# A change to a kernel

A Trainium2 kernel in raw Bass. Each change is traced through the code before it is run; then its result is given, and at the end why.

## The inputs

From the reference program:

~~~python
D_MODEL = 1024
BATCH = 1
SEQ = 256
DEPTH = 2
CHUNK = 64
Q_BLOCK = 128
N_MIXERS = 2
EPS = 1e-6
A_HEADS = 8
A_LAT = 128
IDX_HEADS = 8
IDX_DIM = 64
TOPK_MAX = 256
A_Q_COLS = A_HEADS * A_LAT
A_IN_COLS = A_Q_COLS + A_LAT + IDX_HEADS * IDX_DIM + IDX_DIM + IDX_HEADS
B_HEADS = D_MODEL // 256
B_DK = D_MODEL // B_HEADS
B_DV = 2 * B_DK
B_IN_COLS = 2 * D_MODEL + 2 * (B_HEADS * B_DV)
ROPE_BASE = 10000.0
D_FF = 2816
CONV_W = 3
N_A = (DEPTH + N_MIXERS - 1) // N_MIXERS
N_B = DEPTH // N_MIXERS
DEPTH_2 = 1
D_INNER = 2 * D_MODEL
SSD_HEAD_DIM = 64
SSD_HEADS = D_INNER // SSD_HEAD_DIM
SSD_GROUPS = 4
SSD_HEADS_PER_GROUP = SSD_HEADS // SSD_GROUPS
SSD_STATE = 128
CONV_WIDTH = 4
CHUNK_2 = 128
XBC_WIDTH = D_INNER + 2 * SSD_GROUPS * SSD_STATE
DT_MIN = 0.001
DT_MAX = 0.1
POOL_WINDOWS = (2, 4, 8, 16)
POOL_GROUPS = len(POOL_WINDOWS)
POOL_WIDTH = D_MODEL
POOL_GROUP_WIDTH = POOL_WIDTH // POOL_GROUPS
N_BRANCHES = 2
D_FF_2 = 4 * D_MODEL
N_MOD = 6
NORM_EPS = 1e-5
def setup_inputs(seed=0):
    out = dict(first_inputs(seed))
    for name, value in second_inputs(seed + 1).items():
        if name != "x":
            out[name + "_2"] = value
    return out
def setup_inputs(seed=0):
    import zlib
    import numpy as np
    out = dict(_drawn_inputs(seed))
    spreads = {}
    factors = {'a_q_g': 8.0,
     'a_k_g': 7.49,
     'b_out_g': 5.631,
     'f_conv_b': 4.674,
     'b_ada_2': 3.62,
     'norm_mix_w_2': 2.911,
     'conv_b_2': 36.677,
     'd_skip_2': 156.948,
     'ssd_norm_w_2': 5.224,
     'norm_mlp_w_2': 3.694}
    for name, (base, spread) in spreads.items():
        noise = np.random.default_rng([zlib.crc32(name.encode()), seed]).standard_normal(out[name].shape)
        drawn = base * np.exp(spread * noise) if base else spread * noise
        out[name] = __import__('jax').numpy.asarray(drawn.astype(out[name].dtype))
    for name, factor in factors.items():
        out[name] = (out[name] * factor).astype(out[name].dtype)
    return out
~~~

## The kernel

This version passes the check below. Parts that the changes do not touch are left out, as marked.

~~~python
from contextlib import ExitStack
import numpy as np
import concourse.bass as bass
from concourse import mybir
F32 = mybir.dt.float32
F32R = mybir.dt.float32r
BF16 = mybir.dt.bfloat16
ALU = mybir.AluOpType
ACT = mybir.ActivationFunctionType
AX = mybir.AxisListType
P = 128
SEQ, DM = 256, 1024
NT = DM // P
NB = SEQ // P
FF_PAIRS = 2816 // P
# ... lines 16 to 18 left out
GROUPS, GROUP_HEADS, SSD_HEADS, SSD_P = 4, 8, 32, 64
EPS_A, EPS_B = 1e-6, 1e-5
MASKED, TAKEN = -3.0e38, -3.3e38
SEEN = 384
# ... lines 23 to 31 left out
S_DT = S_FFN1 + 3 * FF_PAIRS
S_GRP = S_DT + 1
# ... lines 34 to 46 left out
COL, PARAMS = {}, 0
# ... lines 48 to 50 left out
_widths = [("ident", P), ("ones", P), ("halves", 2), ("dup", P), ("cos", SEQ), ("sin", SEQ), ("decay", HEADS_B * SEEN),
           ("admit", SEEN), ("tri", SEEN), ("ramp", 4 * 16)]
CC, CONSTS = {}, 0
for _name, _w in _widths:
    CC[_name] = CONSTS
    CONSTS += _w
def val(base, it=None, step=0):
# ... lines 58 to 60 left out
        self.eng, self.sem, self.n, self.it, self.per = eng, sem, 0, None, 0
# ... lines 62 to 66 left out
        self.it, self.per, self.start = it, per, self.n
    def leave(self, turns):
        assert self.n - self.start == self.per, (self.n - self.start, self.per)
        self.n, self.it, self.per = self.start + self.per * turns, None, 0
def build(nc, x, stream, ada, c_rows, params, consts, out):
    ctx = ExitStack()
    with ctx:
# ... lines 74 to 80 left out
        a_hi, a_lo = sb("a_hi", [P, NT, SEQ], F32R), sb("a_lo", [P, NT, SEQ], F32R)
# ... lines 82 to 91 left out
        par, con = sb("par", [P, PARAMS]), sb("con", [P, CONSTS])
# ... lines 93 to 100 left out
        arena = sb("arena", [P, ARENA])
        ps = ctx.enter_context(nc.psum_tensor("ps", [P, 8, 512], F32))
        top = [0]
        def area(*shape):
            n = int(np.prod(shape))
            piece = arena[:, top[0]:top[0] + n]
            top[0] += n
            assert top[0] <= ARENA, top[0]
            names = " ".join(f"d{i}" for i in range(len(shape)))
            if len(shape) == 1:
                return piece
            return piece.rearrange(f"p ({names}) -> p {names}", **{f"d{i}": s for i, s in enumerate(shape)})
        def const(name, n, rows=P, at=0):
            return con[0:rows, CC[name] + at:CC[name] + at + n]
        def pcol(name, at=0, rows=P, n=1):
            return par[0:rows, COL[name] + at:COL[name] + at + n]
        ident, ones = const("ident", P), const("ones", P)
# ... lines 118 to 123 left out
        a_hi_ready, a_ready = sem("a_hi_ready"), sem("a_ready")
# ... lines 125 to 140 left out
        def split_hi(act, s, it=None, ds=0):
# ... lines 142 to 145 left out
        def split_lo(dve, s, it=None, ds=0):
# ... lines 147 to 149 left out
        def slab_ready(pe, s, it=None, ds=0):
# ... lines 151 to 155 left out
        def slab_gemm(pe, s, o, hi, lo, it=None, ds=0, first=True, last=True, each=None):
            slab_ready(pe, s, it, ds)
            for k in range(NT):
                if each:
                    each(k)
                t = slice(k * P, (k + 1) * P)
                mm = mm3(pe, o, w_hi[:, s % RING, t], w_lo[:, s % RING, t], hi[:, k], lo[:, k],
                         first and k == 0, last and k == NT - 1)
            mm.then_inc(w_used, 1)
        def two_slabs(pe, s, outs, hi, lo, each):
            slab_ready(pe, s + 1)
            for k in range(NT):
                each(k)
                t = slice(k * P, (k + 1) * P)
                for i, o in enumerate(outs):
                    n = (s + i) % RING
                    mm = mm3(pe, o, w_hi[:, n, t], w_lo[:, n, t], hi[:, k], lo[:, k], k == 0, k == NT - 1)
                    if k == NT - 1:
                        mm.then_inc(w_used, 1)
        def both_slab(pe, s, bank, both, it=None, ds=0, first=True, last=True):
# ... lines 176 to 181 left out
        def down_slab(pe, s, hi, lo, first, last, it=None, ds=0):
# ... lines 183 to 226 left out
        def ready(s, base):
            def wait_on(pe):
                def each(k):
                    pe.wait_ge(s, base + k + 1)
                return each
            return wait_on
# ... lines 233 to 250 left out
        def row_root(act, r, sums, at, bank, n, eps, it=None):
            act.wait_ge(sums, at)
            act.activation(row_y, ps[:, bank, 0:SEQ], ACT.Abs_reciprocal_sqrt, bias=eps_cols[eps], scale=1.0 / n).then_inc(root_ready, 1)
        def row_inv(dve, step, r, bank, n, eps, o, done, it=None):
# ... lines 255 to 268 left out
        def vec_inv(dve, step, v, eps):
# ... lines 270 to 272 left out
            step(dve.tensor_scalar(diag[:, 0], ident, inv_tok[:, 0:1], None, ALU.mult))
            dve.tensor_scalar(diag[:, 1], ident, inv_tok[:, 1:2], None, ALU.mult).then_inc(diag_ready, 1)
        def act_prep_pair(act, v, j, g):
            for m in (2 * j, 2 * j + 1):
                if g:
                    act.wait_ge(res_ready, NT * v + m + 1)
                    act.activation(a_hi[:, m], res[:, m], ACT.Copy, scale=pcol(g, m)).then_inc(a_hi_ready, 1)
            act.wait_ge(res_ready, NT * v + 2 * j + 2)
            act.activation(sq[:, 2 * j:2 * j + 2], res[:, 2 * j:2 * j + 2], ACT.Square).then_inc(sq_ready, 2)
        def act_prep(act, v, m, g):
            act.wait_ge(res_ready, NT * v + m + 1)
            act.activation(a_hi[:, m], res[:, m], ACT.Copy, scale=pcol(g, m)).then_inc(a_hi_ready, 1)
# ... lines 285 to 288 left out
        def vec_prep(dve, v, m, g):
            dve.wait_ge(a_hi_ready, NT * v + m + 1)
            dve.scalar_tensor_tensor(out=a_lo[:, m], in0=res[:, m], scalar=pcol(g, m), in1=a_hi[:, m].bitcast(F32),
                                     op0=ALU.mult, op1=ALU.subtract).then_inc(a_ready, 1)
        def hi_ahead(act, s, it=None, ds=0):
            if s < SLABS:
                split_hi(act, s, it, ds)
        def lo_ahead(dve, s, it=None, ds=0):
            if s < SLABS:
                split_lo(dve, s, it, ds)
        def out_pe(pe, s0, two, hi, lo, taken, base, each=(None, None)):
            for m in range(NT):
# ... lines 301 to 303 left out
                if two:
                    slab_gemm(pe, s0 + 2 * m, o, hi, lo, last=False, each=None if m else each[0])
                    slab_gemm(pe, s0 + 2 * m + 1, o, hi[:, NT:2 * NT], lo[:, NT:2 * NT], first=False, each=None if m else each[1])
                else:
                    slab_gemm(pe, s0 + m, o, hi, lo, each=None if m else each[0])
# ... lines 309 to 343 left out
        def dot(dve, i, o, it=None, loads=0):
# ... lines 345 to 386 left out
        def attention_pe(pe):
# ... lines 388 to 393 left out
            for m in range(NT):
                if m in (0, 4):
                    pe.wait_ge(x_in if m == 0 else x_in_2, 16)
                for b in range(NB):
                    mm = pe.transpose(x_part(m)[:, b * P:(b + 1) * P], x_tok[:, b, m * P:(m + 1) * P], ident)
# ... lines 399 to 401 left out
            def operand(k):
                pe.wait_ge(a_ready, k + 1)
            def in_slab(n, each=None):
                slab_gemm(pe, n, ps[:, in_bank(n), 0:SEQ], a_hi, a_lo, each=each)
            def key_sums(n):
# ... lines 407 to 409 left out
                for b in range(NB):
# ... lines 411 to 413 left out
                    elif n == 1:
                        pe.matmul(ps[:, 6, 2 + b:3 + b], key_squares[0:IDX_DIM, 1, t], ones[0:IDX_DIM, 0:1], start=True, stop=True)
                        mm = pe.matmul(ps[:, 6, 32 + 8 * b:40 + 8 * b], kw_f[64:72, t], con[64:72, CC["ident"] + 64:CC["ident"] + 72],
# ... lines 417 to 457 left out
            for b in range(NB):
                mm = pe.transpose(ps[:, 2, b * P:(b + 1) * P], c_f[:, b * P:(b + 1) * P], ident)
# ... lines 460 to 487 left out
            def turn(h):
# ... lines 489 to 491 left out
                for c in range(3):
                    mm = pe.transpose(ps[:, 6, c * P:(c + 1) * P], prob[:, h % 2, c * P:(c + 1) * P], ident)
# ... lines 494 to 525 left out
        def attention_act(act):
# ... lines 527 to 531 left out
            def high(m):
                act.wait_ge(turned, m // 2 + 1)
                act.activation(a_hi[:, m], x_part(m), ACT.Copy, scale=pcol("mix_g0", m)).then_inc(a_hi_ready, 1)
# ... lines 535 to 550 left out
            def relu(n):
# ... lines 552 to 554 left out
                act.activation(rel[:, n % 2], ps[:, 4 + n % 2, :], ACT.Relu).then_inc(rel_ready, 1)
# ... lines 556 to 581 left out
            for b in range(NB):
                ins = act.activation(c_tok[:, b], ps[:, 2, b * P:(b + 1) * P], ACT.Copy, scale=inv_tok[:, b:b + 1])
# ... lines 584 to 605 left out
            def exps(h):
# ... lines 607 to 609 left out
                for b in range(NB):
                    act.activation(prob[:, h % 2, q_part[b]], logit[:, h % 2, q_part[b]], ACT.Exp, bias=low[:, h % 2, b:b + 1],
                                   scale=q_scale[:, b, h:h + 1], accum_out=mass[:, h % 2, b:b + 1]).then_inc(exp_ready, 1)
# ... lines 613 to 620 left out
            act.activation(table_probe[:, 2:3], ident[:, 0:1], ACT.Exp).then_inc(act_step, 1)
# ... lines 622 to 642 left out
        def attention_vec(dve, step):
# ... lines 644 to 646 left out
            def lower(m):
                dve.wait_ge(a_hi_ready, m // 2 * 2 + 2)
                dve.scalar_tensor_tensor(out=a_lo[:, m], in0=x_part(m), scalar=pcol("mix_g0", m), in1=a_hi[:, m].bitcast(F32),
                                         op0=ALU.mult, op1=ALU.subtract).then_inc(a_ready, 1)
# ... lines 651 to 673 left out
            for o, scale in ((inv_lat, 1.0 / LAT), (inv_idx, 1.0 / IDX_DIM), (inv_w, float((HEADS_A * IDX_DIM) ** -0.5))):
                ins = dve.scalar_tensor_tensor(out=o, in0=inv_tok[:, :], scalar=scale, in1=inv_tok[:, :], op0=ALU.mult, op1=ALU.mult)
# ... lines 676 to 683 left out
            for i in range(4):
                ins = dve.tensor_scalar(diag[:, i], ident, rs_root[:, i:i + 1], inv_tok[:, i % 2:i % 2 + 1], ALU.mult, ALU.mult)
# ... lines 686 to 802 left out
        def ffn_pe(pe, L, s0, v):
            def up_half(p, half, it=None, each=None):
                if p >= 2:
                    pe.wait_ge(f["up_out"], val(2 * FF_PAIRS * L + 2 * (p - 2) + half + 1, it, 2 * UNROLL))
                slab_gemm(pe, pair_at(s0, p) + half, ps[:, 6 - 2 * (p % 2) + half, 0:SEQ], a_hi, a_lo, it, 3 * UNROLL, each=each)
# ... lines 808 to 813 left out
            if L:
                up_half(0, 0, each=ready(a_ready, NT * v)(pe))
# ... lines 816 to 818 left out
            else:
                two_slabs(pe, s0, [ps[:, 6 + half, 0:SEQ] for half in range(2)], a_hi, a_lo, ready(a_ready, NT * v)(pe))
# ... lines 821 to 835 left out
        def ffn_act(act, L, s0, v, next_gain):
# ... lines 837 to 839 left out
            def tap(p, half, it=None):
# ... lines 841 to 843 left out
                act.activation(conv[:, p % 2, half], up[:, p % 2, half], ACT.Identity, bias=prm(p, 6 + half, it),
                               scale=prm(p, 3 * half + 2, it)).then_inc(f["tap"], 1)
# ... lines 846 to 853 left out
            def pair(p, it=None):
# ... lines 855 to 859 left out
                if p == 0:
                    norm_root(act, v, EPS_A)
                    act.activation(table_probe[:, 5 + L:6 + L], ident[:, 0:1], ACT.Silu).then_inc(act_step, 1)
# ... lines 863 to 1003 left out
        def retention_pe(pe):
            def v_slab(s, i, it):
                slab_ready(pe, s, it, HEAD)
                for kk in range(2):
                    k = 2 * i + kk
                    w = slice(kk * 512, (kk + 1) * 512)
                    for b in range(NB):
                        t = slice(b * P, (b + 1) * P)
                        mm = mm3(pe, ps[:, 4 + b, :], a_hi[:, k, t], a_lo[:, k, t], w_hi[:, s % RING, w], w_lo[:, s % RING, w],
# ... lines 1013 to 1033 left out
            def head(h, it=None):
                for j in range(12):
# ... lines 1036 to 1042 left out
                    elif h == 0 and j == 0:
                        two_slabs(pe, own, [ps[:, i, 0:SEQ] for i in range(2)], a_hi, a_lo, ready(a_ready, 2 * NT)(pe))
                    elif h or j > 1:
                        slab_gemm(pe, own, ps[:, j % 4, 0:SEQ], a_hi, a_lo, it, HEAD)
# ... lines 1047 to 1059 left out
            def tile_of(n):
                def each(k):
                    pe.wait_ge(y_operand, n + k + 1)
                return each
            out_pe(pe, S_BOUT, True, b_hi, b_lo, res_ready, 3 * NT, (tile_of(0), tile_of(NT)))
        def retention_act(act):
            def head(h, it=None):
# ... lines 1067 to 1069 left out
                for j in range(12):
# ... lines 1071 to 1074 left out
                    if j == 7:
                        act.wait_ge(w_used, val(s + 1, it, HEAD))
                        for b in range(NB):
                            act.activation(v_tok[:, b], ps[:, 4 + b, :], ACT.Copy, scale=inv_tok[:, b:b + 1]).then_inc(v_ready, 1)
# ... lines 1079 to 1094 left out
        def retention_vec(dve, step):
# ... lines 1096 to 1104 left out
            def head(h, it=None):
# ... lines 1106 to 1112 left out
                for j in range(12):
# ... lines 1114 to 1126 left out
                    if j == 7:
                        dve.wait_ge(qk_ready, per_head(1, 1, h, it))
                        dve.tensor_tensor(decayed, ps[:, 7, 0:SEEN], const("decay", SEEN) if it is None else con[:, bass.ds(it * SEEN + CC["decay"] + SEEN * h, SEEN)],
# ... lines 1130 to 1169 left out
        mlp_shift = mod[:, MOD[5][1]:MOD[5][1] + NT].unsqueeze(2).broadcast_to((P, NT, 2))
        def mix_shift(m):
            return mod[:, m:m + 1]
        def mod_act(act):
            def gain(m):
                act.wait_ge(res_ready, NT * 4 + m + 1)
                act.activation(gained[:, m], res[:, m], ACT.Copy, scale=eff_scale[:, 0, m:m + 1]).then_inc(gained_ready, 1)
# ... lines 1177 to 1182 left out
            for m in range(NT):
                act.wait_ge(scaled_ready, m + 1)
                act.activation(a_hi[:, m], gained[:, m], ACT.Identity, bias=mix_shift(m)).then_inc(a_hi_ready, 1)
        def mod_vec(dve, step):
# ... lines 1187 to 1193 left out
            def scale(m):
                dve.wait_ge(gained_ready, m + 1)
                dve.tensor_tensor(gained[:, m], gained[:, m], inv[:, :], ALU.mult).then_inc(scaled_ready, 1)
            def low(m):
                dve.wait_ge(a_hi_ready, NT * 4 + m + 1)
                dve.scalar_tensor_tensor(out=a_lo[:, m], in0=gained[:, m], scalar=mix_shift(m), in1=a_hi[:, m].bitcast(F32),
                                         op0=ALU.add, op1=ALU.subtract).then_inc(a_ready, 1)
            scale(0)
            scale(1)
            for m in range(NT):
                if m + 2 < NT:
                    scale(m + 2)
                low(m)
        GRP = 12
        top[0] = 0
        u_f = area(NT, SEQ)
        cv = area(6, SEQ)
        z_s = area(4, SEQ)
        inv_s = area(SEQ)
        tail = top[0]
        x_tok2 = area(NB, 512)
        y_seen = area(4 * SEQ + 2 * SEEN)
        y_f = y_seen[:, 0:4 * SEQ].rearrange("p (a t) -> p a t", a=4)
        seen = [y_seen[:, c:c + SEEN] for c in (4 * SEQ, 4 * SEQ + SEEN, 0, SEEN)]
        cum_rows = nc.dram_tensor("cum_rows", (GROUPS, GROUP_HEADS * SEQ), F32, kind="Internal").ap()
        cum_all = c_hi.bitcast(F32)
        cb = area(SEEN)
        cum = area(SEQ)
        dt_tok, cum_tok = area(NB, SSD_HEADS), area(NB, SSD_HEADS)
# ... lines 1223 to 1229 stand in the diff
        gates = area(2 * NT, SEQ)
        top[0] = 0
        merged = area(2, SEQ)
        part, low_part = area(2, 2, SEQ), area(2, 2, SEQ)
        assert top[0] <= tail
        win = [cv[:, 0:2], cv[:, 2:4]]
        dt_x_ready, dt_e_ready, decay_a, dt_ready = sem("dt_x_ready"), sem("dt_e_ready"), sem("decay_a"), sem("dt_ready")
        tap_done, conv_done, act_done, z_done, u_done = (sem(n) for n in ("tap_done", "conv_done", "act_done", "z_done", "u_done"))
        cb_ready, cb_masked, own_ready, own_copied = sem("cb_ready"), sem("cb_masked"), sem("own_ready"), sem("own_copied")
        x_turned, x_tok_ready = sem("x_turned"), sem("x_tok_ready")
        rows_stored, rows_landed, first_gaps, gap_ready, exp_done, seen_ready, y_done = (
            sem(n) for n in ("rows_stored", "rows_landed", "first_gaps", "gap_ready", "exp_done", "seen_ready", "y_done"))
        yz_ready, ysq_ready, ysum_ready, inv_s_ready = (sem(n) for n in ("yz_ready", "ysq_ready", "ysum_ready", "inv_s_ready"))
        z_silu, yn_ready, yhi_ready, yssd_ready = sem("z_silu"), sem("yn_ready"), sem("yhi_ready"), sem("yssd_ready")
        gate_ready, pooled_ready, pooled_hi, pooled_operand = (sem(n) for n in ("gate_ready", "pooled_ready", "pooled_hi", "pooled_operand"))
        pw_ready, pw_hi, pw_operand = sem("pw_ready"), sem("pw_hi"), sem("pw_operand")
        parts_ready, merged_ready, merged_hi, merged_operand = (sem(n) for n in ("parts_ready", "merged_ready", "merged_hi", "merged_operand"))
        low_parts, parts_gated = sem("low_parts"), sem("parts_gated")
        POOL_AT = (1, 4, 6, 9)
        def gate_at(m):
            return S_GATE + m + (2 if m >= GATES_FIRST else 0)
        def in_group(n, per, g, it):
            return val(n + per * g, it, per)
# ... lines 1253 to 1259 stand in the diff
                elif 2 <= j < 4 and g:
                    pe.wait_ge(u_done, in_group(j - 1, 2, g - 1, it))
                elif 4 <= j < 10:
                    pe.wait_ge(conv_done, in_group(j - 3, 6, g, it))
                elif j >= 10:
                    pe.wait_ge(z_done, in_group(j - 9, 4, g, it))
                slab_gemm(pe, S_GRP + GRP * g + j, ps[:, j % 4, 0:SEQ], a_hi, a_lo, it, GRP)
            def tail_sums(g, it):
                pe.wait_ge(sq_added, in_group(ADDED_SSD + 2, 2, g, it))
                pe.matmul(ps[:, 5, 0:SEQ], ones, sq[:, 0], start=True, stop=True).then_inc(ysum_ready, 1)
            def group(g, it=None):
                def products():
                    if g:
                        pe.wait_ge(yz_ready, in_group(1, 1, g - 1, it))
                    else:
                        pe.wait_ge(dt_x_ready, 1)
                    pe.wait_ge(act_done, in_group(2, 6, g, it))
                    for b in range(NB):
                        mm = pe.matmul(ps[:, 4, b * SEQ:b * SEQ + SEQ - b * P], cv[:, 0, b * P:(b + 1) * P], cv[:, 1, b * P:SEQ],
                                       start=True, stop=True)
                    mm.then_inc(cb_ready, 1)
                def turn_steps():
                    pe.wait_ge(dt_x_ready, 1)
                    for b in range(NB):
                        mm = pe.matmul(ps[:, 5, SSD_HEADS * b:SSD_HEADS * (b + 1)], dt_x[0:SSD_HEADS, b * P:(b + 1) * P],
                                       con[0:SSD_HEADS, CC["ident"]:CC["ident"] + SSD_HEADS], start=True, stop=True)
                    mm.then_inc(own_ready, 1)
                def running():
                    pe.wait_ge(dt_x_ready, 3)
                    pe.matmul(ps[0:SSD_HEADS, 5, SEQ:2 * SEQ], dt_tok[:, 0], steps, start=True, stop=False)
                    pe.matmul(ps[0:SSD_HEADS, 5, SEQ + P:2 * SEQ], dt_tok[:, 1], steps[:, 0:P], start=False, stop=True).then_inc(own_ready, 1)
# ... lines 1291 to 1298 stand in the diff
                    if g:
                        pe.wait_ge(inv_s_ready, in_group(1, 1, g - 1, it))
                    else:
                        pe.wait_ge(own_copied, 1)
                    for b in range(NB):
                        for t in range(4):
                            mm = pe.transpose(ps[:, 5 + b, t * P:(t + 1) * P], cv[:, 2 + t, b * P:(b + 1) * P], ident)
                        mm.then_inc(x_turned, 1)
                def head_pair(q):
                    pe.wait_ge(seen_ready, in_group(2 * q + 2, 8, g, it))
                    if q == 0:
                        pe.wait_ge(x_tok_ready, in_group(2, 2, g, it))
                    if q == 2:
                        pe.wait_ge(cb_masked, in_group(1, 1, g, it))
                    pair = (2 * q, 2 * q + 1)
                    o = [ps[SSD_P * i:SSD_P * (i + 1), 7 if q < 2 else 4, (q % 2) * SEQ:(q % 2 + 1) * SEQ] for i in range(2)]
                    for i, j in enumerate(pair):
                        pe.matmul(o[i], x_tok2[:, 0, j * SSD_P:(j + 1) * SSD_P], seen[j % 4][:, 0:SEQ], start=True, stop=False)
                    for i, j in enumerate(pair):
# ... lines 1318 to 1324 stand in the diff
                        products()
                    if j == 0 and not g:
                        turn_steps()
                    if j == 3 and not g:
                        running()
                    if j == 4 and not g:
                        own()
                    if j == 6:
                        turn()
                    if j >= 8:
                        head_pair(j - 8)
            group(0)
            with pe.Fori(0, GROUPS - 1) as it:
                group(1, it)
            def pools():
                pe.wait_ge(pooled_operand, GROUPS)
                pe.wait_ge(yssd_ready, GROUPS)
                for a in range(2):
                    s = S_POOL + a
                    slab_ready(pe, s)
                    for n in range(4):
                        for k in range(2):
                            t = slice((2 * n + k) * P, (2 * n + k + 1) * P)
                            i = 4 * a + 2 * (n // 2) + k
                            mm = mm3(pe, ps[:, 4 + 2 * a + n // 2, (n % 2) * SEQ:(n % 2 + 1) * SEQ], w_hi[:, s % RING, t], w_lo[:, s % RING, t],
                                     c_hi[:, i], c_lo[:, i], k == 0, k == 1)
                    mm.then_inc(w_used, 1)
            for m in range(2 * NT):
# ... lines 1353 to 1360 left out
                slab_gemm(pe, gate_at(m), ps[:, m % 4, 0:SEQ], a_hi, a_lo)
# ... lines 1362 to 1366 left out
            def merge_tile(m, it=None):
# ... lines 1368 to 1373 left out
                else:
                    slab_gemm(pe, s, ps[:, bank, 0:SEQ], b_hi, b_lo, last=False)
                    slab_gemm(pe, s + 1, ps[:, bank, 0:SEQ], b_hi[:, NT:2 * NT], b_lo[:, NT:2 * NT], first=False)
                    slab_gemm(pe, s + 2, ps[:, bank + 1, 0:SEQ], c_hi, c_lo)
# ... lines 1378 to 1382 left out
            out_pe(pe, S_WOUT, False, a_hi, a_lo, res_ready, 5 * NT, (ready(merged_operand, 0)(pe),))
        def ssd_act(act):
            mod_act(act)
            act.activation(c_hi_wide[:, :, SEQ:SEQ + 2], mlp_shift, ACT.Copy).then_inc(shift_hi, 1)
            hi_ahead(act, S_DT + 4)
            act.activation(neg_a[0:SSD_HEADS, :], pcol("a_log", 0, SSD_HEADS), ACT.Exp).then_inc(decay_a, 1)
            def tail(j, g, it):
                if j == 1:
                    act.wait_ge(yz_ready, in_group(1, 1, g, it))
                    act.activation(sq[:, 0:4], z_s, ACT.Square).then_inc(ysq_ready, 1)
                if j == 3:
                    row_root(act, RS_SSD + g, ysum_ready, in_group(1, 1, g, it), 5, 512, EPS_B, it)
                if j == 6:
                    act.wait_ge(yn_ready, in_group(1, 1, g, it))
                    o = slice(4 * g, 4 * g + 4) if it is None else bass.ds(it * 4 + 4 * g, 4)
                    act.activation(b_hi[:, o], y_f, ACT.Copy).then_inc(yhi_ready, 1)
            def group(g, it=None):
                def prm(t, j):
                    c = COL["grp"] + 38 * g + 5 * t + j
                    return par[:, c:c + 1] if it is None else par[:, bass.ds(it * 38 + c, 1)]
                def used(j):
                    act.wait_ge(w_used, val(S_GRP + GRP * g + j + 1, it, GRP))
                def silu(j):
                    act.wait_ge(conv_done, in_group(j + 1, 6, g, it))
                    act.activation(cv[:, j], cv[:, j], ACT.Silu).then_inc(act_done, 1)
                def gaps(k):
                    for b in range(NB):
# ... lines 1410 to 1417 stand in the diff
                    else:
# ... lines 1419 to 1432 stand in the diff
                    act.wait_ge(z_done, in_group(4, 4, g, it))
                    act.activation(z_s, z_s, ACT.Silu).then_inc(z_silu, 1)
                for j in range(GRP):
                    if g and j != 6:
                        tail(j, g - 1, it)
# ... lines 1438 to 1446 stand in the diff
                        gate_silu()
                    used(j)
                    if j < 6:
                        act.activation(cv[:, j], ps[:, j % 4, 0:SEQ], ACT.Identity, bias=prm(j, 4), scale=prm(j, 3)).then_inc(tap_done, 1)
                        if j == 0 and not g:
                            act.wait_ge(dt_x_ready, 2)
                            act.activation(dt_e, dt_e, ACT.Exp, scale=-1.0).then_inc(dt_e_ready, 1)
                    elif j < 10:
                        act.activation(z_s[:, j - 6], ps[:, j % 4, 0:SEQ], ACT.Copy).then_inc(z_done, 1)
                    else:
                        o = u_f[:, 2 * g + j - 10] if it is None else u_f[:, bass.ds(it * 2 + 2 * g + j - 10, 1)].rearrange("p a t -> p (a t)")
                        act.activation(o, ps[:, j % 4, 0:SEQ], ACT.Copy).then_inc(u_done, 1)
                    if 1 <= j < 6:
                        silu(j - 1)
            group(0)
            with act.Fori(0, GROUPS - 1) as it:
                group(1, it)
            def pools():
                for a in range(2):
                    hi_ahead(act, S_POOL + a + 4)
                    act.wait_ge(w_used, S_POOL + a + 1)
                    for n in range(4):
                        act.activation(sq[:, 4 * a + n], ps[:, 4 + 2 * a + n // 2, (n % 2) * SEQ:(n % 2 + 1) * SEQ], ACT.Copy,
                                       scale=pcol("pool_scale", 4 * a + n)).then_inc(pw_ready, 1)
                    act.wait_ge(pw_ready, 4 * a + 4)
                    act.activation(c_hi[:, 4 * a:4 * a + 4], sq[:, 4 * a:4 * a + 4], ACT.Copy).then_inc(pw_hi, 1)
            for m in range(2 * NT):
                if m == GATES_FIRST:
                    pools()
                tail(m, GROUPS - 1, None)
# ... lines 1477 to 1483 left out
                    act.wait_ge(pooled_ready, g + 1)
                    act.activation(c_hi[:, 2 * g:2 * g + 2], win_of(g), ACT.Copy).then_inc(pooled_hi, 1)
            def merge_tile(m, it=None):
                for n in range(3):
                    split_hi(act, S_MERGE + 3 * m + n + 4, it, 6)
                if m < NT - 1:
                    act.wait_ge(w_used, val(S_MERGE + 3 * m + 3, it, 6))
                    for n in range(2):
                        ins = act.activation(low_part[:, m % 2, n], ps[:, 2 * (m % 2) + n, SEQ:2 * SEQ], ACT.Copy)
                    ins.then_inc(low_parts, 1)
                act.wait_ge(merged_ready, val(m + 1, it, 2))
                o = a_hi[:, m] if it is None else a_hi[:, bass.ds(it * 2 + m, 1)].rearrange("p a t -> p (a t)")
                act.activation(o, merged[:, m % 2], ACT.Copy).then_inc(merged_hi, 1)
            with act.Fori(0, NT // 2 - 1) as it:
                for m in range(2):
                    merge_tile(m, it)
            for m in range(NT - 2, NT):
                merge_tile(m)
            load_root_table(act, 5)
            for m in range(NT):
                hi_ahead(act, S_WOUT + m + 4)
                act.wait_ge(res_ready, NT * 5 + m + 1)
                act.activation(c_hi[:, m], res[:, m], ACT.Copy, scale=eff_scale[:, 1, m:m + 1]).then_inc(a_hi_ready, 1)
                square(act, 5, m)
        def win_of(g):
# ... lines 1509 to 1514 stand in the diff
            lo_ahead(dve, S_DT + 3)
            h = slice(0, SSD_HEADS)
            dve.wait_ge(w_used, S_DT + 1)
            dve.tensor_scalar(dt_x[h], ps[h, 4, 0:SEQ], pcol("dt_bias", 0, SSD_HEADS), None, ALU.add).then_inc(dt_x_ready, 1)
            def steps_by_token():
                dve.wait_ge(own_ready, 1)
                step(dve.tensor_copy(dt_s, ps[:, 5, 0:2 * SSD_HEADS]))
                dve.scalar_tensor_tensor(out=dt_e, in0=dt_s, scalar=-1.0, in1=dt_s, op0=ALU.mult, op1=ALU.max).then_inc(dt_x_ready, 1)
            def softplus():
                dt = dt_tok.rearrange("p b h -> p (b h)")
                dve.wait_ge(dt_e_ready, 1)
                step(dve.tensor_scalar(dt_z, dt_e, 2.0, None, ALU.add))
                step(dve.reciprocal(dt_z, dt_z))
                step(dve.tensor_tensor(dt_z, dt_z, dt_e, ALU.mult))
                step(dve.tensor_tensor(dt_e, dt_z, dt_z, ALU.mult))
                step(dve.tensor_scalar(dt, dt_e, 1.0 / 15, None, ALU.mult))
                for n in range(13, 1, -2):
                    step(dve.scalar_tensor_tensor(out=dt, in0=dt, scalar=1.0 / n, in1=dt_e, op0=ALU.add, op1=ALU.mult))
                step(dve.scalar_tensor_tensor(out=dt, in0=dt, scalar=1.0, in1=dt_z, op0=ALU.add, op1=ALU.mult))
                step(dve.tensor_scalar(dt, dt, 2.0, None, ALU.mult))
                dve.scalar_tensor_tensor(out=dt, in0=dt_s, scalar=0.0, in1=dt, op0=ALU.max, op1=ALU.add).then_inc(dt_x_ready, 1)
            def rows():
                dve.wait_ge(own_ready, 2)
                dve.wait_ge(decay_a, 1)
                dve.tensor_scalar(cum[h, :], ps[h, 5, SEQ:2 * SEQ], neg_a[h, 0:1], -1.0, ALU.mult, ALU.mult).then_inc(dt_ready, 1)
# ... lines 1540 to 1542 left out
            def skip(t, g, it):
                dve.wait_ge(y_done, in_group(4 * (t // 2) + 4, 8, g, it))
                step(dve.scalar_tensor_tensor(out=cv[:, 2 + t], in0=cv[:, 2 + t], scalar=prm(30 + t, g, it),
                                              in1=ps[:, 4 if t // 2 else 7, (t % 2) * SEQ:(t % 2 + 1) * SEQ], op0=ALU.mult, op1=ALU.add))
            def tail(j, g, it):
                if j == 0:
                    skip(2, g, it)
                    skip(3, g, it)
                    dve.wait_ge(z_silu, in_group(1, 1, g, it))
                    dve.tensor_tensor(z_s, cv[:, 2:6], z_s, ALU.mult).then_inc(yz_ready, 1)
                if j == 2:
                    dve.wait_ge(ysq_ready, in_group(1, 1, g, it))
                    add_four(dve, ADDED_SSD + 2 * g, 2, it)
                if j == 3:
                    row_inv(dve, step, RS_SSD + g, 5, 512, EPS_B, inv_s, inv_s_ready, it)
                if j == 6:
                    dve.wait_ge(inv_s_ready, in_group(1, 1, g, it))
                    for t in range(4):
                        ins = dve.scalar_tensor_tensor(out=y_f[:, t], in0=z_s[:, t], scalar=prm(34 + t, g, it), in1=inv_s,
                                                       op0=ALU.mult, op1=ALU.mult)
                    ins.then_inc(yn_ready, 1)
                if j == 7:
                    dve.wait_ge(yhi_ready, in_group(1, 1, g, it))
                    o = slice(4 * g, 4 * g + 4) if it is None else bass.ds(it * 4 + 4 * g, 4)
                    dve.tensor_tensor(b_lo[:, o], y_f, b_hi[:, o].bitcast(F32), ALU.subtract).then_inc(yssd_ready, 1)
            def group(g, it=None):
                def heads_of(c, n=1):
                    return slice(c, c + n) if it is None else bass.ds(it * GROUP_HEADS + GROUP_HEADS * g + c, n)
                def gaps(k):
                    if k == 2:
                        dve.wait_ge(rows_landed, in_group(16, 16, g, it))
                    if k == 2 and g:
                        dve.wait_ge(yssd_ready, in_group(1, 1, g - 1, it))
                    if k >= 4:
                        dve.wait_ge(y_done, in_group(k - 3, 8, g, it))
                    for b in range(NB):
                        c = slice(0, SEQ) if b == 0 else slice(SEQ, SEEN)
                        dve.tensor_scalar(seen[k % 4][:, c], cum_all[:, k, b * P:SEQ], cum_tok[:, b, heads_of(k)], 0.0,
                                          ALU.subtract, ALU.min).then_inc(gap_ready, 1)
                def weighted(k0):
                    for k in (k0, k0 + 1):
                        dve.wait_ge(exp_done, in_group(k + 1, 8, g, it))
                        dve.tensor_tensor(seen[k % 4], seen[k % 4], cb, ALU.mult).then_inc(seen_ready, 1)
                for j in range(GRP):
                    if g and j != 7:
# ... lines 1588 to 1593 stand in the diff
                            ins = dve.scalar_tensor_tensor(out=cv[:, j, n:SEQ], in0=ps[:, j % 4, 0:SEQ - n], scalar=prm(5 * j + 3 - n, g, it),
                                                           in1=cv[:, j, n:SEQ], op0=ALU.mult, op1=ALU.add)
# ... lines 1596 to 1612 stand in the diff
                                              ps[:, 5 + b, :].rearrange("p (h d) -> p h d", h=GROUP_HEADS),
                                              dt_tok[:, b, heads_of(0, GROUP_HEADS)].unsqueeze(2).broadcast_to((P, GROUP_HEADS, SSD_P)), ALU.mult).then_inc(x_tok_ready, 1)
                    if g and j == 7:
                        tail(j, g - 1, it)
                    if j > 8:
                        weighted(2 * (j - 8))
                    if j in (9, 10):
                        gaps(2 * (j - 7))
                        gaps(2 * (j - 7) + 1)
                    if j >= 7:
                        split_lo(dve, S_GRP + GRP * g + j + 3, it, GRP)
                    if j == 7:
                        weighted(0)
                        gaps(2)
                        gaps(3)
                    if j == 11:
                        skip(0, g, it)
                        skip(1, g, it)
                        split_lo(dve, S_GRP + GRP * g + j + 4, it, GRP)
            group(0)
            with dve.Fori(0, GROUPS - 1) as it:
                step.enter(it, 18)
                group(1, it)
            step.leave(GROUPS - 1)
            dve.wait_ge(u_done, 2 * GROUPS)
# ... lines 1638 to 1670 left out
            for m in range(2 * NT):
                if m == GATES_FIRST:
                    pools()
                tail(m, GROUPS - 1, None)
# ... lines 1675 to 1680 left out
            def merge_tile(m, it=None):
# ... lines 1682 to 1701 left out
                lo, hi = (x[:, m] if it is None else x[:, bass.ds(it * 2 + m, 1)].rearrange("p a t -> p (a t)") for x in (a_lo, a_hi.bitcast(F32)))
# ... lines 1703 to 1710 left out
            def lower(m):
                dve.wait_ge(a_hi_ready, NT * 5 + m + 1)
                dve.scalar_tensor_tensor(out=c_lo[:, m], in0=res[:, m], scalar=eff_scale[:, 1, m:m + 1], in1=c_hi[:, m].bitcast(F32),
                                         op0=ALU.mult, op1=ALU.subtract).then_inc(a_ready, 1)
# ... lines 1715 to 1744 left out
        def mlp_pe(pe):
            def up_tile(n, it=None, each=None):
                slab_gemm(pe, up_at(n), ps[:, 4 + n % 3, 0:SEQ + 2], c_hi_wide, c_lo_wide, it, 6, each=each)
# ... lines 1748 to 1762 left out
            def turn_res(r):
                b, half = r // 2, r % 2
                for m in range(4):
                    mm = pe.transpose(ps[:, r, m * P:(m + 1) * P], res[:, 4 * half + m, b * P:(b + 1) * P], ident)
# ... lines 1767 to 1769 left out
            up_tile(0, each=ready(a_ready, 5 * NT)(pe))
# ... lines 1771 to 1795 left out
        def mlp_act(act):
            def relu_of(n, it=None):
# ... lines 1798 to 1800 left out
                act.activation(relu[:, n % 3], up_m[:, n % 3], ACT.Relu, bias=up_shift[:, n % 3:n % 3 + 1]).then_inc(relu_ready, 1)
# ... lines 1802 to 1830 left out
            for b in range(NB):
# ... lines 1832 to 1836 left out
                act.activation(result[:, b, 0:512], result[:, b, 0:512], ACT.Copy, scale=inv_end[:, b:b + 1]).then_inc(half_0_ready, 1)
        def mlp_vec(dve, step):
# ... lines 1839 to 1869 left out
            dve.wait_ge(rows_landed, ROWS_LANDED + 32)
# ... lines 1871 to 1896 left out
        def _(sp):
            sp.dma_start(con[:, 0:P], consts[:, 0:P]).then_inc(small_in, 16)
# ... lines 1899 to 1924 left out
            sp.dma_start(con[:, P:CC["cos"]], consts[:, P:CC["cos"]]).then_inc(ones_in, 16)
            load_range(2, RING)
            load_range(RING, RING + 2)
            sp.dma_start(const("admit", SEEN), consts[:, CC["admit"]:CC["tri"]]).then_inc(admit_in, 16)
            load_range(RING + 2, S_AOUT)
            sp.dma_start(con[:, CC["cos"]:CC["admit"]], consts[:, CC["cos"]:CC["admit"]]).then_inc(tables_in, 16)
            sp.dma_start(con[:, CC["tri"]:CONSTS], consts[:, CC["tri"]:CONSTS]).then_inc(tables_in, 16)
# ... lines 1932 to 1964 left out
        def _(pool):
            ada_loads(pool)
            pool.wait_ge(dt_ready, 1)
            pool.dma_start(cum_rows.rearrange("g (h t) -> (g h) t", t=SEQ), cum[0:SSD_HEADS, :]).then_inc(rows_stored, 16)
            pool.wait_ge(rows_stored, 16)
            for g in range(GROUPS):
                if g:
                    pool.wait_ge(first_gaps, 4 * g)
                    pool.wait_ge(gap_ready, 12 * g)
                pool.dma_start(cum_all, cum_rows[g:g + 1].rearrange("a (h t) -> a h t", t=SEQ).broadcast_to((P, GROUP_HEADS, SEQ))).then_inc(rows_landed, 16)
# ... lines 1975 to 1979 left out
            pool.dma_start(gate_row, row_cols[0:1].broadcast_to((P, DM))).then_inc(rows_landed, 16)
            pool.dma_start(final_row, row_cols[1:2].broadcast_to((P, DM))).then_inc(rows_landed, 16)
# ... lines 1982 to 2000 left out
def _stream(a):
# ... lines 2002 to 2022 left out
    out.append(_tiles(np.concatenate([dt, np.zeros((DM, P - SSD_HEADS), dt.dtype)], axis=1)))
# ... lines 2024 to 2044 left out
def _params(a):
    cols = np.zeros((P, PARAMS), np.float32)
    def put(name, rows, at=0):
        rows = np.asarray(rows)
        cols[:rows.shape[-1], COL[name] + at:COL[name] + at + rows.shape[0]] = rows.T
# ... lines 2050 to 2076 left out
def _consts():
    c = np.zeros((P, CONSTS), np.float32)
    i, t = np.arange(P), np.arange(SEQ)
    def put(name, x):
        c[:x.shape[0], CC[name]:CC[name] + x.shape[1]] = x
    put("ident", np.eye(P))
# ... lines 2083 to 2091 left out
    for h in range(HEADS_B):
        d = np.where(gap >= 0, np.exp(np.maximum(gap, 0) * log_gamma[h]), 0.0) * 256.0 ** -0.5
        c[:, CC["decay"] + SEEN * h:CC["decay"] + SEEN * (h + 1)] = d
# ... lines 2095 to 2100 left out
    for g in range(4):
        win = 2 ** (g + 1)
        c[:, CC["ramp"] + 16 * g:CC["ramp"] + 16 * (g + 1)] = win / np.minimum(np.arange(16) + 1, win)
    return c
_OUT = (1, SEQ, DM)
def kernel(**inputs):
# ... lines 2107 to 2109 left out
    arrays = {"x": a["x"][0], "stream": _stream(a),
              "ada": np.ascontiguousarray(a["w_ada_2"][0].T).reshape(ADA_TILES, P, DM),
              "c_rows": np.broadcast_to(a["c_2"], (P, DM)).copy(), "params": _params(a), "consts": _consts()}
# ... lines 2113 to 2118 left out
~~~

## The check

Each version is built for the chip and then run in the instruction-level simulator with its race detector on. The run must end, and the outputs must be finite and agree with the reference within bounds. A version can fail by a data race, a semaphore race, a deadlock, NaN or inf, wrong values, a read of memory that it has not written, or a refusal by the build. The simulator fills memory that was never written with NaN and refuses most reads of bytes that still belong to an earlier tile.

## Change 1, to the kernel above

~~~diff
--- before.py
+++ after.py
@@ -1223,7 +1223,7 @@
         neg_a = area(1)
         end = top[0]
         top[0] = tail + 2 * 512
-        dt_x, steps = area(SEQ), area(SEQ)
+        dt_x, steps, head_row = area(SEQ), area(SEQ), area(2, P)
         dt_s, dt_e, dt_z = (area(2 * SSD_HEADS) for _ in range(3))
         assert top[0] <= tail + 1024 + 4 * SEQ
         top[0] = tail
@@ -1253,7 +1253,7 @@
         def ssd_pe(pe):
             for k in range(NT):
                 sum_squares(pe, 4, k)
-            slab_gemm(pe, S_DT, ps[:, 4, 0:SEQ], a_hi, a_lo, each=ready(a_ready, 4 * NT)(pe))
+            two_slabs(pe, S_DT, [ps[:, 4, 0:SEQ], ps[:, 0, 0:SEQ]], a_hi, a_lo, ready(a_ready, 4 * NT)(pe))
             def slab(j, g, it):
                 if j < 2 and g:
                     pe.wait_ge(z_done, in_group(j + 3, 4, g - 1, it))
@@ -1291,8 +1291,10 @@
                 def own():
                     pe.wait_ge(dt_ready, 1)
                     for b in range(NB):
-                        mm = pe.matmul(ps[:, 5, SSD_HEADS * (2 + b):SSD_HEADS * (3 + b)], cum[0:SSD_HEADS, b * P:(b + 1) * P],
-                                       con[0:SSD_HEADS, CC["ident"]:CC["ident"] + SSD_HEADS], start=True, stop=True)
+                        pe.matmul(ps[:, 5, SSD_HEADS * (2 + b):SSD_HEADS * (3 + b)], cum[0:SSD_HEADS, b * P:(b + 1) * P],
+                                  con[0:SSD_HEADS, CC["ident"]:CC["ident"] + SSD_HEADS], start=True, stop=True)
+                    for k in range(2):
+                        mm = pe.matmul(ps[:, 7, k * SEQ:(k + 1) * SEQ], head_row[0:SSD_HEADS, k], cum[0:SSD_HEADS, :], start=True, stop=True)
                     mm.then_inc(own_ready, 1)
                 def turn():
                     pe.wait_ge(act_done, in_group(6, 6, g, it))
@@ -1318,7 +1320,8 @@
                         pe.matmul(o[i][:, P:SEQ], x_tok2[:, 1, j * SSD_P:(j + 1) * SSD_P], seen[j % 4][:, SEQ:SEEN],
                                   start=False, stop=True).then_inc(y_done, 1)
                 for j in range(GRP):
-                    slab(j, g, it)
+                    if j or g:
+                        slab(j, g, it)
                     if j == 2 and g:
                         tail_sums(g - 1, it)
                     if j == 4:
@@ -1410,8 +1413,8 @@
                         c = slice(0, SEQ) if b == 0 else slice(SEQ, SEEN)
                         h = GROUP_HEADS * g + k
                         h = slice(h, h + 1) if it is None else bass.ds(it * GROUP_HEADS + h, 1)
-                        act.activation(seen[k % 4][:, c], cum_all[:, k, b * P:SEQ], ACT.Relu, bias=cum_tok[:, b, h],
-                                       scale=-1.0).then_inc(first_gaps, 1)
+                        row = cum_all[:, k, b * P:SEQ] if g else ps[:, 7, k * SEQ + b * P:(k + 1) * SEQ]
+                        act.activation(seen[k % 4][:, c], row, ACT.Relu, bias=cum_tok[:, b, h], scale=-1.0).then_inc(first_gaps, 1)
                 def exps(k):
                     if k < 2:
                         act.wait_ge(first_gaps, in_group(2 * k + 2, 4, g, it))
@@ -1419,14 +1422,13 @@
                         act.wait_ge(gap_ready, in_group(2 * k - 2, 12, g, it))
                     act.activation(seen[k % 4], seen[k % 4], ACT.Exp, scale=-1.0 if k < 2 else 1.0).then_inc(exp_done, 1)
                 def first_distances():
-                    act.wait_ge(rows_landed, in_group(16, 16, g, it))
-                    if not g:
+                    if g:
+                        act.wait_ge(rows_landed, in_group(16, 16, g, it))
+                    else:
                         act.wait_ge(own_copied, 1)
                     gaps(0)
                     gaps(1)
                 def decays(k):
-                    if k == 0 and not g:
-                        first_distances()
                     exps(k)
                     exps(k + 1)
                 def gate_silu():
@@ -1438,9 +1440,10 @@
                     split_hi(act, S_GRP + GRP * g + j + 4, it, GRP)
                     if j == 6:
                         silu(5)
-                    if g and j == 6:
+                    if j == 6:
                         first_distances()
-                        tail(j, g - 1, it)
+                        if g:
+                            tail(j, g - 1, it)
                     if 7 <= j < 11:
                         decays(2 * (j - 7))
                     if j == 10:
@@ -1509,6 +1512,7 @@
             return win[g % 2]
         def ssd_vec(dve, step):
             dve.tensor_scalar(steps, const("tri", SEQ), -1.0, None, ALU.is_gt)
+            dve.tensor_copy(head_row[0:SSD_HEADS], con[0:SSD_HEADS, CC["ident"]:CC["ident"] + 2].unsqueeze(2).broadcast_to((SSD_HEADS, 2, P)))
             mod_vec(dve, step)
             dve.wait_ge(shift_hi, 1)
             dve.tensor_tensor(c_lo_wide[:, :, SEQ:SEQ + 2], mlp_shift, c_hi_wide[:, :, SEQ:SEQ + 2].bitcast(F32), ALU.subtract).then_inc(shift_ready, 1)
@@ -1588,6 +1592,8 @@
                         tail(j, g - 1, it)
                     if j < 7 and not (g and j == 1):
                         split_lo(dve, S_GRP + GRP * g + j + (4 if g and j == 0 else 3), it, GRP)
+                    if not g and j == 0:
+                        steps_by_token()
                     if j < 6:
                         dve.wait_ge(tap_done, in_group(j + 1, 6, g, it))
                         for n in range(1, 4):
@@ -1596,17 +1602,19 @@
                             if n < 3:
                                 step(ins)
                         ins.then_inc(conv_done, 1)
-                    if not g and j in (0, 1, 3):
-                        {0: steps_by_token, 1: softplus, 3: rows}[j]()
+                    if not g and j in (0, 2):
+                        {0: softplus, 2: rows}[j]()
                     if j == 5:
                         dve.wait_ge(cb_ready, in_group(1, 1, g, it))
                         dve.scalar_tensor_tensor(out=cb, in0=const("tri", SEEN), scalar=-1.0, in1=ps[:, 4, 0:SEEN],
                                                  op0=ALU.is_gt, op1=ALU.mult).then_inc(cb_masked, 1)
-                    if j == 5 and not g:
+                    if j == 4 and not g:
                         dve.wait_ge(own_ready, 3)
                         dve.tensor_copy(cum_tok.rearrange("p b h -> p (b h)"), ps[:, 5, 64:128]).then_inc(own_copied, 1)
                         dve.wait_ge(own_copied, 1)
                     if j == 7:
+                        if not g:
+                            dve.wait_ge(cb_masked, 1)
                         for b in range(NB):
                             dve.wait_ge(x_turned, in_group(b + 1, 2, g, it))
                             dve.tensor_tensor(x_tok2[:, b].rearrange("p (h d) -> p h d", h=GROUP_HEADS),
~~~

### Trace

1. Hunks, in order.
 - Arena: `head_row = area(2, P)` inserted after `steps`; `dt_s`, `dt_e`, `dt_z` move up 256 columns.
 - PE: `S_DT` and slab 0 of group 0 become one `two_slabs`, into banks 4 and 0.
 - PE `own`: two matmuls into bank 7; `own_ready` moves to the last of them.
 - PE loop: `slab(0)` skipped in group 0.
 - ACT `gaps`: group 0 reads bank 7 in place of `cum_all`.
 - ACT `first_distances`: group 0 drops the `rows_landed` wait; its call moves from `decays(0)` to j=6.
 - DVE: a `head_row` copy at the start; `steps_by_token` before conv 0; `softplus` at j=0, `rows` at j=2; the `cum_tok` copy at j=4; a new `cb_masked` wait at j=7.

2. Space. From `tail+1024`: `dt_x` 0:256, `steps` 256:512, `head_row` 512:768, `dt_s` 768:832, `dt_e` 832:896, `dt_z` 896:960. The assertion allows 1024, so it holds. `y_seen` starts at the same place because `x_tok2` is 2*512. `seen[2]` is 0:384, `seen[3]` 384:768, and `seen[0]`, `seen[1]` start at 1024 and 1408.

3. Can `seen[3]` overwrite `head_row` before PE has read it? `gaps(3)` runs on DVE at j=7. DVE has waited `own_ready` 3 at j=4, and that increment sits on the last `head_row` matmul. The Trainium skill's TensorE page says matmuls complete in program order, so both reads are finished. `dt_x` and `steps`, under `seen[2]` and `seen[3]`, are read by the matmuls behind `own_ready` 1 and 2, which are finished too. `y_f` is written in the tail of the next group, later still.

4. Who writes `head_row` before PE reads it? `dve.tensor_copy(head_row[0:SSD_HEADS], ...)` covers partitions 0:32, both k, all 128 columns, and `own` reads exactly those partitions. The copy carries no increment. DVE is strict FIFO, and before `rows` it runs many instructions with waits on semaphores of later DVE work (`step` in `softplus`, for example). `own` waits `dt_ready`, which `rows` raises. The write is therefore behind the read. Whether the preceding phase still uses arena columns 6400:6656 (tail is 19*256=4864) depends on a layout that is left out.

5. Values of the new product. `con[0:32, ident:ident+2]` holds e0 and e1, broadcast over 128 columns. `head_row[:, k].T @ cum[0:32]` puts row k of `cum` on all 128 partitions, 256 columns each; k=0,1 fill the 512 columns of bank 7. Group 0 needs heads 0 and 1, and `h = 8*0 + k`. The column slices `k*SEQ+b*P:(k+1)*SEQ` have widths 256 and 128, matching `c` of 0:256 and 256:384. Products with 1 and 0 of finite fp32 values reproduce `cum`. The operands are F32 in SBUF, the output is one bank, and ACT may read PSUM. All legal.

6. `two_slabs`. It waits `slab_ready(S_DT+1)` before any product. Could that split come only after the products? ACT calls `hi_ahead(act, S_DT + 4)` after `mod_act`, and DVE calls `lo_ahead(dve, S_DT + 3)` after `mod_vec`. Splits advance by index, so `S_DT+1` belongs earlier. The closing loops of `mod_act` and `mod_vec` contain no split, so it is not behind the `a_ready` increments either; the exact earlier calls are left out. `each(k)` waits `a_ready` 33 to 40, as before.
 `w_used` rises once per slab, first for bank 4 and then for bank 0: `S_DT+1`, then `S_GRP+1`. DVE's `wait_ge(w_used, S_DT + 1)` and ACT's `used(0)` at `S_GRP+1` keep their meaning. The two accumulations use different banks, so `first_mm` in one clears nothing of the other.

7. Is bank 0 free so early? The first `a_ready` of this phase comes from `low(0)`, behind `scale`, which multiplies by `inv`; that needs the sum of squares over all of `res`. So the preceding products have been evacuated and the sums read. DVE reading bank 4 for `dt_x` while PE finishes bank 0 is no bank conflict.

8. Group 0, j=0. PE goes straight to `turn_steps`, waiting `dt_x_ready` 1, which DVE raised before its group. DVE splits `S_GRP+3`, then `steps_by_token` waits `own_ready` 1 and raises `dt_x_ready` to 2. ACT raises `tap_done` 1 before waiting for that 2, then raises `dt_e_ready`. DVE takes `tap_done` 1, convolves, and `softplus` takes `dt_e_ready`, giving `dt_x_ready` 3. No cycle.

9. `rows` at j=2 waits `own_ready` 2, from `running` at PE j=3. Could slab 3 wait for DVE beyond j=2? In group 0 slabs 1 to 3 have no bank wait. Slab 3 needs lo of `S_GRP+3`, split at DVE j=0; its hi is `S_DT+4`, split before the group. `running` needs `dt_x_ready` 3, already given. So `rows` proceeds and raises `dt_ready`.

10. The `cum_tok` copy at j=4 waits `own_ready` 3. PE at j=4 runs slab 4 (`conv_done` 1), `products` (`act_done` 2) and `own` (`dt_ready` 1). `act_done` 2 is `silu(1)` at ACT j=2, needing `conv_done` 2 from DVE j=1. Before the copy, DVE needs `tap_done` 5, which follows slab 4 and needs no `own`. No cycle. `cb` at j=5 then takes `cb_ready` 1, already raised.

11. ACT at j=6 takes `conv_done` 6 from DVE j=5, then `own_copied` 1 from j=4. Is bank 7 ordered for ACT? `own_copied` follows DVE's wait for `own_ready` 3, the last bank 7 matmul. Next on bank 7, PE writes `head_pair(0)` at j=8, behind `seen_ready` 2. That needs `exp_done` 2, hence `first_gaps` 4, hence all four ACT reads. DVE reads bank 7 only in `skip(0)`, after `y_done`. The earlier ffn pairs and norm sums were consumed before `a_ready`. Closed.

12. The dropped `rows_landed` wait. In group 0 `cum_all` is now read by DVE only, and `gaps(2)` keeps `wait_ge(rows_landed, 16)`. The group 1 load still waits `first_gaps` 4 and `gap_ready` 12; the latter counts DVE's reads of rows 2 to 7, two each. For g=1 ACT waits 32, reached only by both loads.

13. Moving the copy removes a wait that stood after `cb`. Does `weighted(0)` read `cb` unordered on DVE? The VectorE page warns that a same-engine read after write is unsafe without a wait. The new `dve.wait_ge(cb_masked, 1)` at j=7 restores it. `cum_tok` keeps its own `own_copied` wait at j=4. Other groups run the old order.

14. The counted loops. `step.enter(it, 18)` covers `group(1, it)`, whose steps are untouched: `steps_by_token`, `softplus` and `rows` are under `not g`. `if j or g` keeps slab 0 for g=1, so 12 slabs per turn remain.

15. No fault stands. The riskiest new access is ACT's read of bank 7 at j=6, closed by `own_copied` behind `own_ready` 3, with the next write closed by `seen_ready`. The remaining uncertainty is the earlier arena user under `head_row` and the hidden split calls. The forecast is that the check passes.

Verdict before the run: it passes the check (chance of passing: 84 in 100).

### Result

The version passed the check. It also gave the right result on a Trainium2 chip.

## Why change 1 passed

A near version failed with a data race:

~~~text
RaceCondition: Single-core race (core 0)
READ(arena) without proper synchronization with prior op WRITE(arena) which is DVE instruction #1143, but this READ is only synchronized with DVE instructions through #1142.
Prior Instruction I-10505 : DVE TensorScalarPtr wait:S[cb_ready]>=1 out=[dt.float32@arena_set+7680:[[9180, 128], [1, 384]]] in=[dt.float32@con_set+2818:[[3266, 128], [1, 384]], -1, dt.float32@ps_set+2048:[[4096, 128], [1, 384]]] op0=AluOpType.is_gt reverse0=False op1=AluOpType.mult reverse1=False apply_transpose=False is_tensor_scalar_addr=False is_scalar_tensor_tensor=True is_tensor_tensor_scan=False negate_second_output=False  update:S[cb_masked]++1
[cut]
~~~

From that version to this one:

~~~diff
--- before.py
+++ after.py
@@ -1614,4 +1614,6 @@
                         dve.wait_ge(own_copied, 1)
                     if j == 7:
+                        if not g:
+                            dve.wait_ge(cb_masked, 1)
                         for b in range(NB):
                             dve.wait_ge(x_turned, in_group(b + 1, 2, g, it))
~~~

The easiest place to break is `cb`. DVE writes it at j=5 and `weighted(0)` multiplies by it on the same engine at j=7. The kernel before the change copied `cum_tok` after `cb` and then waited `own_copied`, so that wait also covered the `cb` write. Change 1 moves the copy and its wait to j=4, ahead of `cb`. The new `dve.wait_ge(cb_masked, 1)` in group 0 takes their place, since `cb_masked` is raised by the `cb` instruction itself.

The near version lacks just those two lines. Its message names the prior write as the instruction with `wait:S[cb_ready]>=1` and `update:S[cb_masked]++1`, DVE #1143. The read was synchronized only through #1142. The reader is not printed; it is likely `weighted(0)`. The rule is on the VectorE page: program order alone does not make a same-engine read after write safe.

Later groups do not need the new wait. Before `weighted`, their `tail` at j=7 waits `yhi_ready`, which ACT raises after `yn_ready`, and DVE raises that after `cb`.

The bank 7 rows are ordered too. ACT waits `own_copied`, behind `own_ready` 3, and `head_pair(0)` waits `seen_ready` 2 before overwriting them.

The trace in hindsight. The forecast was right, and step 13 decided it: it found the wait that the moved copy took away and the line that restores it. Step 4 says "The write is therefore behind the read"; the true order is the opposite, the read in `own` stands behind the write through `dt_ready`. Step 11 says DVE reads bank 7 "only in `skip(0)`"; `skip(1)` reads it as well, and both wait `y_done`. The other recounted numbers hold. Step 6 on the earlier splits, step 4 on the earlier arena user and step 11 on earlier bank 7 users rested on left-out lines; the pass settles them for this build. Step 5 assumed exact products with 1 and 0; the result shows only agreement within the bounds.

To carry over. When a copy and its wait move earlier on an engine, list every write between the old and the new place whose later same-engine read that wait also covered, and check that each is still covered by a wait or an explicit drain.
